# A change to a kernel

A Trainium2 kernel in raw Bass for eight cores. Each change is traced through the code before it is run; then its result is given, and at the end why.

## The inputs

From the reference program:

~~~python
D_MODEL = 1024
BATCH = 16
SEQ = 4096
DEPTH = 1
DEC_BATCH = 32
DEC_SEQ = 64
PAST_LEN = 4096
CHUNK = 64
D_MIX = D_MODEL
D_A = D_MIX // 2
D_B = D_MIX - D_A
D_IN = 2 * D_A + 3 * D_B
CONV_A_WIDTH = 31
CONV_B_WIDTH = 3
D_FF = -(-8 * D_MODEL // (3 * 256)) * 256
EPS = 1e-6
kernel_name = "hybrid_conformer_shortconv_stream_step"
def setup_inputs(seed: int = 0) -> dict:
    key = jax.random.key(seed)
    ks = jax.random.split(key, 20)
    n = jax.random.normal
    f32 = jnp.float32
    return {
        "x_prompt": n(ks[0], (BATCH, SEQ, D_MODEL), f32),
        "x_sample": n(ks[1], (DEC_BATCH, DEC_SEQ, D_MODEL), f32),
        "cache_conv_a": 0.5 * n(ks[2], (DEPTH, DEC_BATCH, CONV_A_WIDTH - 1, D_A), f32),
        "cache_conv_b": 0.5 * n(ks[3], (DEPTH, DEC_BATCH, CONV_B_WIDTH - 1, D_B), f32),
        "norm_mix_pre": 1.0 + 0.01 * n(ks[4], (DEPTH, D_MODEL), f32),
        "norm_mix_post": 1.0 + 0.01 * n(ks[5], (DEPTH, D_MODEL), f32),
        "w_in": n(ks[6], (DEPTH, D_MODEL, D_IN), f32) * D_MODEL ** -0.5,
        "conv_a_w": n(ks[7], (DEPTH, CONV_A_WIDTH, D_A), f32) * CONV_A_WIDTH ** -0.5,
        "conv_a_b": 0.01 * n(ks[8], (DEPTH, D_A), f32),
        "conv_a_ln_g": 1.0 + 0.01 * n(ks[9], (DEPTH, D_A), f32),
        "conv_a_ln_b": 0.01 * n(ks[10], (DEPTH, D_A), f32),
        "conv_b_w": n(ks[11], (DEPTH, CONV_B_WIDTH, D_B), f32) * CONV_B_WIDTH ** -0.5,
        "w_out": n(ks[12], (DEPTH, D_MIX, D_MODEL), f32) * D_MIX ** -0.5,
        "norm_ffn_pre": 1.0 + 0.01 * n(ks[13], (DEPTH, D_MODEL), f32),
        "norm_ffn_post": 1.0 + 0.01 * n(ks[14], (DEPTH, D_MODEL), f32),
        "w_gate_up": n(ks[15], (DEPTH, D_MODEL, 2 * D_FF), f32) * D_MODEL ** -0.5,
        "w_down": n(ks[16], (DEPTH, D_FF, D_MODEL), f32) * D_FF ** -0.5,
    }
~~~

## The kernel

This version passes the check below. Parts that the changes do not touch are left out, as marked.

~~~python
import numpy as np
import concourse.bass as bass
import concourse.mybir as mybir
from concourse.bass_utils import run_bass_kernel_spmd
F32 = mybir.dt.float32
BF16 = mybir.dt.bfloat16
AF = mybir.ActivationFunctionType
ALU = mybir.AluOpType
D = 1024
DA = 512
DB = 512
DIN = 2560
DFF = 2816
KA = 31
KB = 3
EPS = 1e-6
NDC = 8
NFC = 22
NPAR = 37
RING = 8
NTMP = 9
N_CORES = 8
E_ORDER = [0, 4, 1, 5, 2, 6, 3, 7, 12, 16, 8, 13, 17, 9, 14, 18, 10, 15, 19, 11]
class _Op:
    __slots__ = ("eng", "fn", "deps", "idx", "signal", "dma_slot", "dma_val", "waits", "sigval")
class Prog:
    ENGS = ("pe", "act", "dve", "pool", "sp")
    def __init__(self):
        self.ops = {e: [] for e in self.ENGS}
        self.lastw = {}
        self.readers = {}
        self.dma_cnt = {}
    def op(self, eng, fn, reads=(), writes=(), dma_slot=None):
        o = _Op()
        o.eng = eng
        o.fn = fn
        o.idx = len(self.ops[eng])
        o.signal = False
        deps = []
        for r in reads:
            w = self.lastw.get(r)
            if w is not None:
                deps.append(w)
        for r in writes:
            w = self.lastw.get(r)
            if w is not None:
                deps.append(w)
            deps.extend(self.readers.get(r, ()))
        o.deps = deps
        if dma_slot is not None:
            c = self.dma_cnt.get(dma_slot, 0) + 1
            self.dma_cnt[dma_slot] = c
            o.dma_slot = dma_slot
            o.dma_val = 16 * c
            tok = ("dma", dma_slot, 16 * c)
        else:
            o.dma_slot = None
            o.dma_val = 0
            tok = ("eng", eng, o.idx)
        for r in reads:
            self.readers.setdefault(r, []).append(tok)
        for r in writes:
            self.lastw[r] = tok
            self.readers[r] = []
        self.ops[eng].append(o)
        return o
    def finalize(self):
        for e in self.ENGS:
            seen = {}
            for o in self.ops[e]:
# ... lines 71 to 89 left out
                for de, di in need_eng.items():
                    seen[de] = di
                    waits.append(("eng", de, di))
                    self.ops[de][di].signal = True
                for slot, val in need_dma.items():
                    seen[("dma", slot)] = val
                    waits.append(("dma", slot, val))
                o.waits = waits
        for e in self.ENGS:
# ... lines 99 to 103 left out
    def emit_engine(self, e, eng, esem, dsem):
        for o in self.ops[e]:
            for w in o.waits:
                if w[0] == "eng":
                    eng.wait_ge(esem[w[1]], self.ops[w[1]][w[2]].sigval)
                else:
                    eng.wait_ge(dsem[w[1]], w[2])
            ins = o.fn(eng)
            if o.dma_slot is not None:
                ins.then_inc(dsem[o.dma_slot], 16)
            elif o.signal:
                ins.then_inc(esem[e], 1)
class _Psum:
    def __init__(self):
        self.held = [False] * 8
        self.stamp = [0] * 8
        self.clock = 0
    def alloc1(self):
        free = [b for b in range(8) if not self.held[b]]
        assert free, "out of PSUM banks"
        b = min(free, key=lambda k: self.stamp[k])
        self.held[b] = True
        return b
    def alloc_pair(self):
        free = [b for b in range(0, 8, 2) if not self.held[b] and not self.held[b + 1]]
        assert free, "out of PSUM bank pairs"
        b = min(free, key=lambda k: max(self.stamp[k], self.stamp[k + 1]))
        self.held[b] = self.held[b + 1] = True
        return b
    def release(self, *banks):
        for b in banks:
            assert self.held[b]
            self.held[b] = False
            self.clock += 1
            self.stamp[b] = self.clock
def build_program(NP, SEQ, NS, LS=64):
    assert SEQ % 512 == 0 and (NS * LS) % 128 == 0 and NS * (KA - 1) <= 128
    nc = bass.Bass("TRN2", target_bir_lowering=False)
    P = Prog()
    PS = _Psum()
    def din(name, shape, dt=F32):
        return nc.dram_tensor(name, list(shape), dt, kind="ExternalInput").ap()
    def dout(name, shape, dt=F32):
        return nc.dram_tensor(name, list(shape), dt, kind="ExternalOutput").ap()
# ... lines 148 to 171 left out
    ws_in = nc.dram_tensor("ws_in", [10, 128, 2048], BF16, kind="Internal").ap()
    ws_gu = nc.dram_tensor("ws_gu", [NFC, 128, 2048], BF16, kind="Internal").ap()
    ws_dn = nc.dram_tensor("ws_dn", [12, 128, 2048], BF16, kind="Internal").ap()
    from contextlib import ExitStack
    es = ExitStack()
    def sb(name, shape, dt=F32):
        return es.enter_context(nc.sbuf_tensor(name, list(shape), dt))
# ... lines 179 to 184 left out
    gb_t = [sb(f"gb{i}", [128, D]) for i in range(2)]
# ... lines 186 to 193 left out
    cv_ext = sb("cv_ext", [128, 4, 516])
# ... lines 195 to 203 left out
    ps = es.enter_context(nc.psum_tensor("ps", [128, 4096], F32))
    def bank(b, n=512):
        return ps[:, b * 512:b * 512 + n]
    cnt = {"tmp": 0, "st": 0, "st4": 0}
    tmp_pinned = set()
    def new_tmp(pin=False):
        while True:
            i = cnt["tmp"] % NTMP
            cnt["tmp"] += 1
            if i not in tmp_pinned:
                break
        if pin:
            tmp_pinned.add(i)
        return tmp_t[i], ("tmp", i)
    def new_st():
        i = cnt["st"] % 64
        cnt["st"] += 1
        return st[:, i:i + 1], ("st", i)
    def new_st4():
        i = cnt["st4"] % 16
        cnt["st4"] += 1
        return st4[:, 4 * i:4 * i + 4], ("st4", i)
# ... lines 226 to 244 left out
    ST_IN = [("act", 0), ("act", 1), ("h", 0), ("h", 1)]
    ncnv = {"in": 0, "gu": 0}
    late_stores = []
    LATE = [3]
    pending = []
    gpool = {"ap": [("act", 0), ("act", 1)], "pos": 0, "split": ["act"]}
    def set_pool(ap, split=None):
        gpool["ap"] = ap
        gpool["pos"] = 0
        gpool["split"] = split if split is not None else (["act", "act", "act", "pool"] if len(ap) == 4 else ["act"])
    def pool_of(kind, b):
        x = [("x", 2 * b.buf), ("x", 2 * b.buf + 1)]
        return {"pre": [("act", 0), ("act", 1)], "mid": x + [("act", 0)], "D": x + [("xnT", 0), ("xn", 0)]}[kind]
    stored = set()
    def cast_stage(rs):
        for item in list(pending):
            if rs is None or any(r in rs for r in item[0]):
                pending.remove(item)
                item[1]()
    def convert(kind, idx, slot, keep, pos):
# ... lines 265 to 273 left out
        src = w_in_v if kind == "in" else w_gu_v
# ... lines 275 to 288 left out
        def store():
            P.op("sp", lambda e: e.dma_start(out=ws[idx], in_=dst[:, :]),
                 reads=[dst_r] + outs, writes=[w], dma_slot=("wst", slot))
        def cast():
# ... lines 293 to 304 left out
            if keep:
                late_stores.append((slot, store))
                stored.add((kind, idx))
        if kind == "in" and idx < 4:
            cast()
        else:
            pending.append((srs, cast, slot, pos))
        return outs
    def free_slot(slot):
        while any(v[0] == slot for v in late_stores):
            late_stores.pop(0)[1]()
    def flush_stores():
        while late_stores:
            late_stores.pop(0)[1]()
    class Ring:
        def __init__(self, seq):
            self.seq = seq
            self.pos = 0
            self.used = 0
            self.next = 0
            self.extra = {}
            self.turn = {}
        def emit(self):
# ... lines 328 to 330 left out
            slot = n % RING
            if kind != "dn" and (kind, idx) not in stored:
                turn = self.turn.get(kind, {}).get(idx, 0)
                if kind == "gu":
                    self.turn.setdefault(kind, {})[idx] = turn + 1
                self.extra[n] = convert(kind, idx, slot, kind == "in" or turn >= (idx // 2 + 1) % 2, n)
            else:
                if kind != "gu":
                    flush_stores()
                free_slot(slot)
                src = {"in": ws_in, "gu": ws_gu, "dn": ws_dn}[kind][idx]
                cols = 1024 if kind == "dn" and idx % 6 == 5 else 2048
                parts = [("ringp", slot, dc) for dc in range(NDC)]
                P.op("sp", lambda e: e.dma_start(out=ring[slot][:, 0:cols], in_=src[:, 0:cols]),
                     reads=[("ws", kind, idx)], writes=[("ring", slot)] + parts, dma_slot=("ring", slot))
                self.extra[n] = parts
        def fill(self):
            while self.pos < min(self.used + RING, len(self.seq), self.limit):
                self.emit()
                if self.lag is not None:
                    for item in list(pending):
                        if item[3] <= self.pos - 1 - self.lag:
                            pending.remove(item)
                            item[1]()
        limit = 0
        lag = None
        def get(self, kind, idx):
            n = self.next
            assert self.seq[n] == (kind, idx), (self.seq[n], kind, idx)
            self.next += 1
            assert self.pos > n
            slot = n % RING
            for item in list(pending):
                if item[2] == slot:
                    pending.remove(item)
                    item[1]()
            return ring[slot], [("ring", slot)] + self.extra[n]
        def done(self, k):
            self.used += k
            self.fill()
    IN_COLS = [0, 512, 256, 768, 1536, 2048, 1024, 1792, 2304, 1280]
    P.op("sp", lambda e: e.dma_start(out=ident_f[:], in_=ident_in[:, :]), writes=["ident_f"], dma_slot="c0")
    pstage, pstage_r = new_tmp()
    P.op("sp", lambda e: e.dma_start(out=pstage[0:KA, :], in_=conv_a_w[:, :]), writes=[pstage_r], dma_slot="c2")
    P.op("sp", lambda e: e.dma_start(out=pstage[31:32, :], in_=conv_a_b[:, :]), writes=["ps1"], dma_slot="c3")
    P.op("sp", lambda e: e.dma_start(out=pstage[32:33, :], in_=ln_g[:, :]), writes=["ps2"], dma_slot="c4")
    P.op("sp", lambda e: e.dma_start(out=pstage[33:34, :], in_=ln_b[:, :]), writes=["ps3"], dma_slot="c5")
    P.op("sp", lambda e: e.dma_start(out=pstage[34:37, :], in_=conv_b_w[:, :]), writes=["ps4"], dma_slot="c6")
    gstage, gstage_r = new_tmp()
    for k, g in enumerate((g_pre1, g_pre2)):
        P.op("sp", lambda e, k=k, g=g: e.dma_start(out=gstage[k * NDC:(k + 1) * NDC, 0:128],
# ... lines 382 to 387 left out
    def load_gb():
        for i, g in enumerate((g_post1, g_post2)):
            P.op("act", lambda e, i=i, g=g: e.dma_start(out=gb_t[i][:], in_=g[0, :].partition_broadcast(128)),
                 writes=[("gb", i)], dma_slot=("c1", i))
    tb = PS.alloc1()
    def _ptr(e):
        ins = None
        for c in range(4):
            ins = e.transpose(out=bank(tb)[:, c * 64:c * 64 + NPAR], in_=pstage[0:NPAR, c * 128:(c + 1) * 128],
                              identity=ident_f[0:NPAR, 0:NPAR])
        ins = e.transpose(out=bank(tb)[:, 256:272], in_=gstage[0:16, 0:128], identity=ident_f[0:16, 0:16])
        return ins
    P.op("pe", _ptr, reads=[pstage_r, "ps1", "ps2", "ps3", "ps4", "ident_f", gstage_r, ("gs", 0), ("gs", 1)], writes=[("ps", tb)])
    P.op("dve", lambda e: e.tensor_copy(out=gT[:], in_=bank(tb)[:, 256:272]), reads=[("ps", tb)], writes=["gT"])
    P.op("dve", lambda e: e.tensor_copy(out=pT[:], in_=bank(tb)[:, 0:256].rearrange("p (c k) -> p c k", k=64)[:, 0:4, 0:NPAR]),
         reads=[("ps", tb)], writes=["pT"])
    P.op("dve", lambda e: e.tensor_scalar(out=pT[:, :, 0:KA], in0=pT[:, :, 0:KA], scalar1=0.5, scalar2=None, op0=ALU.mult),
         reads=["pT"], writes=["pT"])
    PS.release(tb)
    def prep_out(after):
        for q in range(2):
            P.op("pool", lambda e, q=q: e.dma_start(out=wo_sb[:, 4 * q:4 * q + 4, :], in_=w_out_v[:, 4 * q:4 * q + 4, :]),
                 reads=after, writes=[("wo", q)], dma_slot=("prep_out", q))
    def prep_dn(after):
        for half in range(2):
            for q in range(6):
                nfc = 4 if q < 5 else 2
                P.op("pool", lambda e, half=half, q=q, nfc=nfc: e.dma_start(
                    out=ws_dn_v[half * 6 + q, :, 0:nfc, :], in_=w_dn_v[:, 4 * q:4 * q + nfc, half * 512:(half + 1) * 512]),
                    reads=after, writes=[("ws", "dn", half * 6 + q)], dma_slot=("prep_dn", half * 6 + q))
    def rstd(ss, ss_r, n=1, en="pool"):
        r, r_r = new_st4()
        if en == "act":
# ... lines 421 to 423 left out
            return r, r_r
        t, t_r = new_st4()
        P.op("pool", lambda e: e.tensor_scalar(out=t[:, 0:n], in0=ss[:, 0:n], scalar1=EPS, scalar2=None, op0=ALU.add),
             reads=[ss_r], writes=[t_r])
        P.op("pool", lambda e: e.tensor_tensor(out=r[:, 0:n], in0=t[:, 0:n], in1=neghalf[:, 0:1].broadcast_to([128, n]), op=ALU.pow),
             reads=[t_r, "neghalf"], writes=[r_r])
        return r, r_r
    def norm_tr(xn, xn_r, dstT, dst_name, tt):
        b = PS.alloc1()
        pb = bank(b).bitcast(BF16)
        def _tr(e):
            ins = None
            for c in range(NDC):
                ins = e.transpose(out=pb[:, c * 128:(c + 1) * 128], in_=xn[:, c * 128:(c + 1) * 128], identity=ident_b[:])
            return ins
        P.op("pe", _tr, reads=[xn_r, "ident_b"], writes=[("ps", b)])
        P.op("act", lambda e: e.activation(out=dstT[:, :, tt * 128:(tt + 1) * 128],
                                           in_=pb.rearrange("p (c t) -> p c t", t=128), func=AF.Copy),
             reads=[("ps", b)], writes=[(dst_name, tt)])
        PS.release(b)
    def dma_tr(xn, xn_r, dstT, dst_name, tt):
        P.op("sp", lambda e: e.dma_start_transpose(out=dstT[:, :, tt * 128:(tt + 1) * 128], in_=xn),
             reads=[xn_r], writes=[(dst_name, tt)], dma_slot=("tr", dst_name, tt))
    class Blk:
        pass
    def make_blocks():
        blks = []
        for s in range(NP):
            nb = SEQ // 512
            for k in range(nb):
                b = Blk()
                b.kind = "p"
                b.nseg, b.L, b.TT = 1, 512, 4
                b.first, b.last = (k == 0), (k == nb - 1)
                b.seqs = [s]
                b.xrows = [x_p[s, k * 512 + t * 128:k * 512 + (t + 1) * 128, :] for t in range(4)]
                b.yrows = [y_p[s, k * 512 + t * 128:k * 512 + (t + 1) * 128, :] for t in range(4)]
                blks.append(b)
        xs = x_s.rearrange("s t d -> (s t) d")
        ys = y_s.rearrange("s t d -> (s t) d")
        spb = 512 // LS
        for k0 in range(0, NS, spb):
# ... lines 466 to 469 left out
            b.TT = b.nseg * LS // 128
            b.first, b.last = True, True
            b.seqs = list(range(k0, k0 + b.nseg))
            b.xrows = [xs[k0 * LS + t * 128:k0 * LS + (t + 1) * 128, :] for t in range(b.TT)]
            b.yrows = [ys[k0 * LS + t * 128:k0 * LS + (t + 1) * 128, :] for t in range(b.TT)]
            blks.append(b)
        for i, b in enumerate(blks):
            b.bi = i
# ... lines 478 to 485 left out
        return blks
    blocks = make_blocks()
    nblk = len(blocks)
    def aview(buf, c, b, lo, n, hist):
        w = hist + b.L
        v = buf[:, c, 0:b.nseg * w].rearrange("p (s l) -> p s l", s=b.nseg)
        return v[:, :, lo:lo + n]
    def nview(ap2d, b):
        return ap2d.rearrange("p (s l) -> p s l", s=b.nseg)
    def load_x(b, q="act"):
        for tt in range(b.TT):
            P.op(q, lambda e, tt=tt: e.dma_start(out=x_t[b.buf][:, tt, :], in_=b.xrows[tt]),
                 writes=[("x", b.buf, tt)], dma_slot=("x", q, b.buf, tt))
    def phase_hist(b):
        if not b.first:
            return
        if b.kind == "p":
            for c in range(4):
                P.op("pool", lambda e, c=c: e.memset(aview(a_ext, c, b, 0, KA - 1, KA - 1), 0.0), writes=[("ahist", c)])
                P.op("pool", lambda e, c=c: e.memset(aview(cv_ext, c, b, 0, KB - 1, KB - 1), 0.0), writes=[("bhist", c)])
            return
        s0, ns = b.seqs[0], b.nseg
        for (cache, K1, buf, hname) in ((cache_a, KA - 1, a_ext, "ahist"), (cache_b, KB - 1, cv_ext, "bhist")):
            stg, stg_r = b.cst[hname]
            rows = ns * K1
            tb1 = PS.alloc1()
            def _tr(e, stg=stg, rows=rows, tb1=tb1):
                ins = None
                for c in range(4):
                    ins = e.transpose(out=bank(tb1)[:, c * 128:c * 128 + rows], in_=stg[0:rows, c * 128:(c + 1) * 128],
                                      identity=ident_f[0:rows, 0:rows])
                return ins
# ... lines 518 to 520 left out
            for c in range(4):
                P.op("dve", lambda e, c=c, tb1=tb1, rows=rows, K1=K1, buf=buf, gain=gain: e.tensor_scalar(
                    out=aview(buf, c, b, 0, K1, K1),
                    in0=bank(tb1)[:, c * 128:c * 128 + rows].rearrange("p (s k) -> p s k", k=K1),
                    scalar1=gain, scalar2=None, op0=ALU.mult),
                    reads=[("ps", tb1)], writes=[(hname, c)])
            PS.release(tb1)
    def load_cache(b):
        if b.kind == "p":
            return
        s0, ns = b.seqs[0], b.nseg
        b.cst = {}
        for (cache, K1, hname) in ((cache_a, KA - 1, "ahist"), (cache_b, KB - 1, "bhist")):
            stg, stg_r = new_tmp(pin=True)
            b.cst[hname] = (stg, stg_r)
            P.op("act", lambda e, stg=stg, cache=cache, rows=ns * K1: e.dma_start(
                out=stg[0:rows, :], in_=cache[s0:s0 + ns].rearrange("s t c -> (s t) c")),
                writes=[stg_r], dma_slot=("cst", hname, b.bi))
    def phase0_sq(b):
        ss4, ss4_r = new_st4()
        for tt in range(b.TT):
            P.op("act", lambda e, tt=tt: e.activation(out=xn_t[tt], in_=x_t[b.buf][:, tt, :], func=AF.Square,
                                                      scale=1.0 / 32.0, accum_out=ss4[:, tt:tt + 1]),
                 reads=[("x", b.buf, tt)], writes=[ss4_r, ("xn", tt)])
        b.r4 = rstd(ss4, ss4_r, b.TT)
    def phase0_scale(b):
        r4, r4_r = b.r4
        for tt in range(b.TT):
            P.op("act", lambda e, tt=tt: e.activation(out=xn_t[tt], in_=x_t[b.buf][:, tt, :], func=AF.Copy,
                                                      scale=r4[:, tt:tt + 1]),
                 reads=[("x", b.buf, tt), r4_r], writes=[("xn", tt)])
    def phase0_tr(b):
        for tt in range(b.TT):
            if b.bi >= 2:
                dma_tr(xn_t[tt], ("xn", tt), b.xT, b.xTr, tt)
                continue
            norm_tr(xn_t[tt], ("xn", tt), b.xT, b.xTr, tt)
    def win_mm(b, piece, q):
        N = b.TT * 128
        bk = PS.alloc1()
        slot, srs = piece
        wv = slot.rearrange("p (dc e) -> p dc e", dc=NDC)
        def _mm(e):
            ins = None
            for dc in range(NDC):
                ins = e.matmul(out=bank(bk, N), lhsT=wv[:, dc, q * 128:(q + 1) * 128], rhs=b.xT[:, dc, 0:N],
                               start=(dc == 0), stop=(dc == NDC - 1))
            return ins
        P.op("pe", _mm, reads=srs + [(b.xTr, t) for t in range(b.TT)], writes=[("ps", bk)])
        return bk
    def p1_chunk(b, c, pv, pg, aux=None):
        N = b.TT * 128
        bv = win_mm(b, pv, c % 2)
        bg = win_mm(b, pg, c % 2)
        sg, sg_r = new_tmp()
        P.op("act", lambda e: e.activation(out=sg[:, 0:N], in_=bank(bg, N), func=AF.Tanh, scale=0.5),
             reads=[("ps", bg)], writes=[sg_r])
        if aux is None:
            dst, dst_r = aview(a_ext, c, b, KA - 1, b.L, KA - 1), [("abody", c)]
        else:
            dst, dst_r = aux[c]
        P.op("dve", lambda e: e.scalar_tensor_tensor(
            out=dst, in0=nview(sg[:, 0:N], b), scalar=1.0, in1=nview(bank(bv, N), b), op0=ALU.add, op1=ALU.mult),
            reads=[("ps", bv), sg_r], writes=dst_r)
        PS.release(bv, bg)
    def phaseA1p1(b):
        for c in range(4):
            if c % 2 == 0:
                pv, pg = W.get("in", c), W.get("in", c + 1)
            p1_chunk(b, c, pv, pg)
            if c % 2 == 1:
                W.done(2)
            yield
    def p2_get(g):
        return W.get("in", 4 + 3 * g), W.get("in", 5 + 3 * g), W.get("in", 6 + 3 * g)
    def p2_chunk(b, c, pieces, mid=None):
        N = b.TT * 128
# ... lines 598 to 600 left out
        bgc = win_mm(b, pc, q)
        if mid is not None:
            mid(c)
        bgb = win_mm(b, pg, q)
        vs, vs_r = new_tmp()
        P.op("act", lambda e: e.activation(out=vs[:, 0:N], in_=bank(bvv, N), func=AF.Copy),
             reads=[("ps", bvv)], writes=[vs_r])
        P.op("dve", lambda e: e.tensor_tensor(
            out=aview(cv_ext, c, b, KB - 1, b.L, KB - 1), in0=nview(bank(bgc, N), b), in1=nview(vs[:, 0:N], b), op=ALU.mult),
            reads=[("ps", bgc), vs_r], writes=[("bbody", c)])
        u, u_r = new_tmp()
        P.op("dve", lambda e: e.tensor_scalar(
            out=nview(u[:, 0:N], b), in0=aview(cv_ext, c, b, 0, b.L, KB - 1), scalar1=pT[:, c, 34:35], scalar2=None, op0=ALU.mult),
            reads=[("bbody", c), ("bhist", c), "pT"], writes=[u_r])
        for k in range(1, KB):
            P.op("dve", lambda e, k=k: e.scalar_tensor_tensor(
                out=nview(u[:, 0:N], b), in0=aview(cv_ext, c, b, k, b.L, KB - 1), scalar=pT[:, c, 34 + k:35 + k],
                in1=nview(u[:, 0:N], b), op0=ALU.mult, op1=ALU.add),
                reads=[("bbody", c), ("bhist", c), "pT", u_r], writes=[u_r])
        mh, mh_r = b.mh[c]
        P.op("dve", lambda e: e.tensor_tensor(out=mh[:, 0:N], in0=bank(bgb, N), in1=u[:, 0:N], op=ALU.mult),
             reads=[("ps", bgb), u_r], writes=[mh_r])
        PS.release(bgc, bvv, bgb)
    def phaseA1p2(b, mid=None):
        for c in range(4):
            if c % 2 == 0:
                pieces = p2_get(c // 2)
            p2_chunk(b, c, pieces, mid)
            if c % 2 == 1:
                W.done(3)
            yield
    def phase_conv(b, skew=3, pe=None, addkey=None):
        N = b.TT * 128
        acv = [nview(ac_t[:, c, 0:N], b) for c in range(4)]
        pe = pe or {}
        def first(c):
            P.op("act", lambda e: e.activation(out=acv[c], in_=aview(a_ext, c, b, 0, b.L, KA - 1), func=AF.Identity,
                                               scale=pT[:, c, 0:1], bias=pT[:, c, 31:32]),
                 reads=[("abody", c), ("ahist", c), "pT"], writes=[("ac", c)])
        def rest():
            order = [(k + skew * c - (len(pe[c][1]) if c == 0 and c in pe else 0), c, k) for c in range(4) for k in range(1 + (len(pe[c][1]) if c in pe else 0), KA)]
            order += [(addkey[c], c, None) for c in pe]
            for _, c, k in sorted(order, key=lambda v: v[0]):
                if k is None:
                    bk = pe[c][0]
                    P.op("dve", lambda e, c=c, bk=bk: e.tensor_tensor(out=ac_t[:, c, 0:N], in0=bank(bk, N), in1=ac_t[:, c, 0:N], op=ALU.add),
                         reads=[("ps", bk), ("ac", c)], writes=[("ac", c)])
                    PS.release(bk)
                else:
                    P.op("dve", lambda e, c=c, k=k: e.scalar_tensor_tensor(
                        out=acv[c], in0=aview(a_ext, c, b, k, b.L, KA - 1), scalar=pT[:, c, k:k + 1], in1=acv[c],
                        op0=ALU.mult, op1=ALU.add),
                        reads=[("abody", c), ("ahist", c), "pT", ("ac", c)], writes=[("ac", c)])
                yield
        return first, rest()
    def phase_tail(b, which, cs=range(4), en="pool"):
        buf, K1, body, hist = (a_ext, KA - 1, "abody", "ahist") if which == "a" else (cv_ext, KB - 1, "bbody", "bhist")
        if b.last:
            if which == "a":
                dst = na_p if b.kind == "p" else na_s
            else:
                dst = nb_p if b.kind == "p" else nb_s
            for si, s in enumerate(b.seqs):
                tb1 = PS.alloc1()
                def _t1(e, si=si, tb1=tb1):
                    ins = None
                    for c in range(4):
                        ins = e.transpose(out=bank(tb1)[0:K1, c * 128:(c + 1) * 128],
                                          in_=aview(buf, c, b, b.L, K1, K1)[:, si, :], identity=ident_f[:])
                    return ins
                P.op("pe", _t1, reads=[(body, c) for c in range(4)] + [(hist, c) for c in range(4)] + ["ident_f"],
                     writes=[("ps", tb1)])
                og, og_r = new_tmp()
                osc = 0.5 if which == "a" else 1.0
                P.op("act", lambda e, tb1=tb1, og=og, osc=osc: e.activation(out=og[0:K1, :], in_=bank(tb1)[0:K1, :], func=AF.Copy, scale=osc),
                     reads=[("ps", tb1)], writes=[og_r])
                PS.release(tb1)
                P.op("act", lambda e, s=s, og=og: e.dma_start(out=dst[s, :, :], in_=og[0:K1, :]),
                     reads=[og_r], writes=[("out", which, b.kind, s)], dma_slot=("o" + which, si))
        else:
            for c in cs:
                P.op(en, lambda e, c=c: e.tensor_copy(out=buf[:, c, 0:K1], in_=buf[:, c, b.L:b.L + K1]),
                     reads=[(body, c), (hist, c)], writes=[(hist, c)])
    def phase_ln(b):
        N = b.TT * 128
        def tadd(o, o_r, x, x_r, y, y_r):
            P.op("dve", lambda e: e.tensor_tensor(out=o, in0=x, in1=y, op=ALU.add), reads=[x_r, y_r], writes=[o_r])
        sqs = []
        for c in range(4):
            sq, sq_r = new_tmp(pin=True)
            P.op("act", lambda e, c=c, sq=sq: e.activation(out=sq[:, 0:N], in_=ac_t[:, c, 0:N], func=AF.Square),
                 reads=[("ac", c)], writes=[sq_r])
            sqs.append((sq[:, 0:N], sq_r))
        s0, s0_r = new_tmp(pin=True)
        s1, s1_r = new_tmp()
        tadd(s0[:, 0:N], s0_r, ac_t[:, 0, 0:N], ("ac", 0), ac_t[:, 1, 0:N], ("ac", 1))
        tadd(s1[:, 0:N], s1_r, ac_t[:, 2, 0:N], ("ac", 2), ac_t[:, 3, 0:N], ("ac", 3))
# ... lines 698 to 701 left out
        yield
        bm = PS.alloc_pair()
        be = bm + 1
        P.op("pe", lambda e: e.matmul(out=bank(bm, N), lhsT=ones_f[:], rhs=s0[:, 0:N], start=True, stop=True),
             reads=[s0_r, "ones_f"], writes=[("ps", bm)])
        P.op("pe", lambda e: e.matmul(out=bank(be, N), lhsT=ones_f[:], rhs=sqs[0][0], start=True, stop=True),
             reads=[sqs[0][1], "ones_f"], writes=[("ps", be)])
        for _, r in sqs:
            tmp_pinned.discard(r[1])
        tmp_pinned.discard(s0_r[1])
        msq, msq_r = new_tmp()
        P.op("act", lambda e: e.activation(out=msq[:, 0:N], in_=bank(bm, N), func=AF.Square), reads=[("ps", bm)], writes=[msq_r])
        rs, rs_r = new_tmp(pin=True)
        P.op("dve", lambda e: e.tensor_tensor(out=rs[:, 0:N], in0=bank(be, N), in1=msq[:, 0:N], op=ALU.subtract),
             reads=[("ps", be), msq_r], writes=[rs_r])
        PS.release(be)
        P.op("act", lambda e: e.activation(out=rs[:, 0:N], in_=rs[:, 0:N], func=AF.Ln, bias=eps_t[:, 0:1]),
             reads=[rs_r, "eps_t"], writes=[rs_r])
        P.op("act", lambda e: e.activation(out=rs[:, 0:N], in_=rs[:, 0:N], func=AF.Exp, scale=-0.5), reads=[rs_r], writes=[rs_r])
        yield
        for c in range(4):
            z, z_r = new_tmp()
            P.op("dve", lambda e, c=c, z=z: e.tensor_tensor(out=z[:, 0:N], in0=ac_t[:, c, 0:N], in1=bank(bm, N), op=ALU.subtract),
                 reads=[("ac", c), ("ps", bm)], writes=[z_r])
            P.op("dve", lambda e, z=z: e.tensor_tensor(out=z[:, 0:N], in0=z[:, 0:N], in1=rs[:, 0:N], op=ALU.mult),
                 reads=[z_r, rs_r], writes=[z_r])
            P.op("act", lambda e, c=c, z=z: e.activation(out=mixT[:, c, 0:N], in_=z[:, 0:N], func=AF.Silu,
                                                        scale=pT[:, c, 32:33], bias=pT[:, c, 33:34]),
                 reads=[z_r, "pT"], writes=[("mixT", c)])
            if c == 3:
                PS.release(bm)
                tmp_pinned.discard(rs_r[1])
            if c % 2 == 1:
                yield
    def hres(b, tt):
        return (b.hr, tt) if b.hr == "h" else b.hr + (tt,)
    yq = []
    def put_y():
        while yq:
            b, u = yq.pop(0)
            P.op("sp", lambda e, b=b, u=u: e.dma_start(out=b.yrows[u], in_=b.h[:, u, :]),
                 reads=[hres(b, u)], writes=[("out", "y", b.bi, u)], dma_slot=("y", u))
    def phaseB(b, en="pool"):
        T = {}
        def sa(tt):
            pb = PS.alloc_pair()
            def _mm(e):
                ins = None
                for half in range(2):
                    for cc in range(NDC):
                        m = mixT[:, cc, tt * 128:(tt + 1) * 128] if cc < 4 else b.mh[cc - 4][0][:, tt * 128:(tt + 1) * 128]
                        ins = e.matmul(out=bank(pb + half), lhsT=m, rhs=wo_sb[:, cc, half * 512:(half + 1) * 512],
                                       start=(cc == 0), stop=(cc == NDC - 1))
                return ins
# ... lines 756 to 762 left out
        def sb_(tt):
            pb, r, r_r = T[tt]
            P.op("dve", lambda e: e.scalar_tensor_tensor(
                out=b.h[:, tt, :], in0=bank(pb, 1024), scalar=r[:, 0:1], in1=gb_t[0][:], op0=ALU.mult, op1=ALU.mult),
                reads=[("ps", pb), ("ps", pb + 1), r_r, ("gb", 0)], writes=[hres(b, tt)])
            PS.release(pb, pb + 1)
            P.op("dve", lambda e: e.tensor_tensor(out=b.h[:, tt, :], in0=b.h[:, tt, :], in1=x_t[b.buf][:, tt, :], op=ALU.add),
                 reads=[hres(b, tt), ("x", b.buf, tt)], writes=[hres(b, tt)])
        def sc(tt):
            ss2, ss2_r = new_st()
            P.op("act", lambda e: e.activation(out=xn_t[tt], in_=b.h[:, tt, :], func=AF.Square,
                                               scale=1.0 / 32.0, accum_out=ss2),
                 reads=[hres(b, tt)], writes=[ss2_r, ("xn", tt)])
            T[tt] = rstd(ss2, ss2_r, 1, en)
        def sd(tt):
            r2, r2_r = T[tt]
            P.op("act", lambda e: e.activation(out=xn_t[tt], in_=b.h[:, tt, :], func=AF.Copy, scale=r2[:, 0:1]),
                 reads=[hres(b, tt), r2_r], writes=[("xn", tt)])
        if b.TT == 4:
            order = [(sa, 0), (sa, 1), (sb_, 0), (sa, 2), (sc, 0), (sb_, 1), (sc, 1), (sa, 3), (sb_, 2), (sd, 0),
# ... lines 783 to 786 left out
        for f, tt in order[:cut]:
            f(tt)
        return [lambda f=f, tt=tt: f(tt) for f, tt in order[cut:]]
    def hn_tr(b, tt):
        if tt < b.TT and b.bi >= 1:
            dma_tr(xn_t[tt], ("xn", tt), hnT, "hnT", tt)
        elif tt < b.TT:
            norm_tr(xn_t[tt], ("xn", tt), hnT, "hnT", tt)
    def phaseD(b):
        N = b.TT * 128
        for j in range(NFC):
            q = j % 2
            if q == 0:
                pg, pu = W.get("gu", j), W.get("gu", j + 1)
            pb = PS.alloc_pair()
            def _mm(e, pg=pg, pu=pu, pb=pb, q=q):
                ins = None
                for gu, pc in enumerate((pg, pu)):
                    wv = pc[0].rearrange("p (dc e) -> p dc e", dc=NDC)
                    for dc in range(NDC):
                        ins = e.matmul(out=bank(pb + gu, N), lhsT=wv[:, dc, q * 128:(q + 1) * 128], rhs=hnT[:, dc, 0:N],
                                       start=(dc == 0), stop=(dc == NDC - 1))
                return ins
            P.op("pe", _mm, reads=pg[1] + pu[1] + [("hnT", t) for t in range(b.TT)], writes=[("ps", pb), ("ps", pb + 1)])
            sg, sg_r = new_tmp()
            P.op("act", lambda e, pb=pb, sg=sg: e.activation(out=sg[:, 0:N], in_=bank(pb, N), func=AF.Silu),
                 reads=[("ps", pb)], writes=[sg_r])
            P.op("dve", lambda e, pb=pb, sg=sg, j=j: e.tensor_tensor(out=actT[:, j, 0:N], in0=bank(pb + 1, N), in1=sg[:, 0:N], op=ALU.mult),
                 reads=[("ps", pb + 1), sg_r], writes=[("actT", j)])
            PS.release(pb, pb + 1)
            if q == 1:
                W.done(2)
            yield
    def phaseE_half(b, half):
        banks = []
        for _ in range((b.TT + 1) // 2):
            p_ = PS.alloc_pair()
            banks += [p_, p_ + 1]
        for extra in banks[b.TT:]:
            PS.release(extra)
        banks = banks[:b.TT]
        for q in range(6):
            nfc = 4 if q < 5 else 2
            slot, srs = W.get("dn", half * 6 + q)
            sl = slot.rearrange("p (fc d) -> p fc d", fc=4)
            def _mm(e, q=q, nfc=nfc, sl=sl):
                ins = None
                for f in range(nfc):
                    fc = 4 * q + f
                    for tt in range(b.TT):
                        ins = e.matmul(out=bank(banks[tt]), lhsT=actT[:, fc, tt * 128:(tt + 1) * 128], rhs=sl[:, f, :],
                                       start=(fc == 0), stop=(fc == NFC - 1))
                return ins
            P.op("pe", _mm, reads=srs + [("actT", 4 * q + f) for f in range(nfc)],
                 writes=[("ps", bk) for bk in banks])
            W.done(1)
            yield
        ss, ss_r = new_st4()
        for tt in range(b.TT):
            jk, jk_r = new_tmp()
            P.op("act", lambda e, tt=tt, jk=jk: e.activation(out=jk[:], in_=bank(banks[tt]), func=AF.Square,
                                                            scale=1.0 / 32.0, accum_out=ss[:, tt:tt + 1]),
                 reads=[("ps", banks[tt])], writes=[ss_r, jk_r])
            if half == 0:
                P.op("act", lambda e, tt=tt: e.activation(out=cv_ext[:, tt, 2:514], in_=bank(banks[tt]), func=AF.Copy),
                     reads=[("ps", banks[tt]), ss_r], writes=[("bbody", tt)])
        if half == 0:
            b.ss0 = (ss, ss_r)
            PS.release(*banks)
        else:
            b.ebanks = banks
            s0, s0_r = b.ss0
            P.op("pool", lambda e: e.tensor_tensor(out=ss[:, 0:b.TT], in0=ss[:, 0:b.TT], in1=s0[:, 0:b.TT], op=ALU.add),
                 reads=[ss_r, s0_r], writes=[ss_r])
            b.er4 = rstd(ss, ss_r, b.TT)
    def phaseE_epi(b, allfirst=False):
        banks = b.ebanks
        r4, r4_r = b.er4
        ts = {}
        def stt(tt, half):
            t, t_r = new_tmp()
            r = r4[:, tt:tt + 1]
            if half == 0:
                P.op("dve", lambda e: e.scalar_tensor_tensor(
                    out=t[:], in0=cv_ext[:, tt, 2:514], scalar=r, in1=gb_t[1][:, 0:512], op0=ALU.mult, op1=ALU.mult),
                    reads=[("bbody", tt), r4_r, ("gb", 1)], writes=[t_r])
            else:
                P.op("dve", lambda e: e.scalar_tensor_tensor(
                    out=t[:], in0=bank(banks[tt]), scalar=r, in1=gb_t[1][:, 512:1024], op0=ALU.mult, op1=ALU.mult),
                    reads=[("ps", banks[tt]), r4_r, ("gb", 1)], writes=[t_r])
                PS.release(banks[tt])
            ts[tt, half] = (t, t_r)
        def add(tt, half):
            t, t_r = ts[tt, half]
            P.op("dve", lambda e: e.tensor_tensor(
                out=b.h[:, tt, half * 512:(half + 1) * 512], in0=b.h[:, tt, half * 512:(half + 1) * 512], in1=t[:], op=ALU.add),
                reads=[hres(b, tt), t_r], writes=[hres(b, tt)])
        if allfirst:
            for u in range(b.TT):
                stt(u, 1)
                tmp_pinned.add(ts[u, 1][1][1])
            yield
        for tt in range(0, b.TT, 2):
            if not allfirst:
                for u in (tt, tt + 1):
                    stt(u, 1)
                yield
            else:
                for u in (tt, tt + 1):
                    tmp_pinned.discard(ts[u, 1][1][1])
            for u in (tt, tt + 1):
                stt(u, 0)
                add(u, 1)
                add(u, 0)
                yq.append((b, u))
            if allfirst:
                put_y()
            yield
    def step(g, n=1):
        for _ in range(n):
            next(g, None)
    def drain(g):
        for _ in g:
            pass
    seq = [("in", k) for k in range(10)]
    for i in range(nblk):
        seq += [("gu", k) for k in range(NFC)] + [("dn", k) for k in range(12)]
        if i + 2 < nblk:
            seq += [("in", k) for k in range(10)]
    W = Ring(seq)
    none = iter(())
    NLATE = 2
    def run(fs):
        for f in fs:
            f()
    PET = {0: list(range(1, 9)), 3: list(range(1, 21))}
    def diag(c, k):
        n = k - 1
        if c == 0:
            return (mixT[:, 0:4, :].rearrange("p j t -> p (j t)").bitcast(F32)[:, n * 128:(n + 1) * 128],
                    [("mixT", n // 2), ("dg", c, k)])
        if n < 12:
            ap = actT[:, 16:22, :].rearrange("p j t -> p (j t)").bitcast(F32)
            return ap[:, n * 128:(n + 1) * 128], [("actT", 16 + n // 2), ("dg", c, k)]
        return gb_t[0][:, (n - 12) * 128:(n - 11) * 128], [("gb", 0), ("dg", c, k)]
    def build_diags():
        for c in PET:
            for k in PET[c]:
                ap, rs = diag(c, k)
                P.op("dve", lambda e, ap=ap, c=c, k=k: e.tensor_scalar(out=ap, in0=ident_f[:], scalar1=pT[:, c, k:k + 1], scalar2=None, op0=ALU.mult),
                     reads=["ident_f", "pT"], writes=[rs[1]])
    def pe_conv(bk, c, ks):
        def _mm(e):
            ins = None
            for k in ks:
                ins = e.matmul(out=bank(bk), lhsT=diag(c, k)[0], rhs=a_ext[:, c, k:k + 512],
                               start=(k == PET[c][0]), stop=(k == PET[c][-1]))
            return ins
        rs = [r for k in ks for r in diag(c, k)[1]]
        P.op("pe", _mm, reads=rs + [("abody", c), ("ahist", c)], writes=[("ps", bk)])
    def startup():
        b0, b1 = blocks[0], blocks[1]
        LATE[0] = 9
        load_x(b0, "sp")
# ... lines 951 to 962 left out
        flush_stores()
        pbk = {0: PS.alloc1(), 3: PS.alloc1()}
        first, conv = phase_conv(b0, 5, {c: (pbk[c], PET[c]) for c in PET}, {0: 18.5, 3: 99})
        P1 = [W.get("in", k) for k in range(4)]
        for c in range(4):
            p1_chunk(b0, c, P1[c // 2 * 2], P1[c // 2 * 2 + 1])
            first(c)
            step(conv, (4, 5, 7, 0)[c])
            if c == 2:
                phase0_sq(b1)
# ... lines 973 to 979 left out
        pe_conv(pbk[3], 3, PET[3][:10])
        step(conv, 31)
        aux = []
        for c in range(4):
            ap = h_t[:, c // 2, (c % 2) * 512:(c % 2) * 512 + 512]
            aux.append((nview(ap, b1), [("h", c // 2), ("hx", c)] if c % 2 == 0 else [("hx", c)]))
        for c in range(4):
            p1_chunk(b1, c, P1[c // 2 * 2], P1[c // 2 * 2 + 1], aux)
            step(conv, 4)
        prep_out([("actT", 8)])
        cast_stage(None)
# ... lines 991 to 994 left out
        for c in range(2):
            p2_chunk(b0, c, P2)
            phase_tail(b0, "b", [c], "dve")
            step(conv, 2)
        cast_stage(None)
        gpool["split"] = ["pool"]
        P2b = p2_get(1)
        for c in range(2, 4):
            p2_chunk(b0, c, P2b)
            phase_tail(b0, "b", [c], "dve")
            step(conv, 2)
        pe_conv(pbk[3], 3, PET[3][10:])
        load_gb()
# ... lines 1008 to 1010 left out
        flush_stores()
        drain(conv)
        phase_tail(b0, "a", range(4), "dve")
        ln = phase_ln(b0)
        step(ln, 2)
        for c in range(4):
            dst = aview(a_ext, c, b1, KA - 1, b1.L, KA - 1)
            P.op("dve", lambda e, dst=dst, c=c: e.tensor_copy(out=dst, in_=aux[c][0]),
                 reads=[("h", c // 2), ("hx", c)], writes=[("abody", c)])
        drain(ln)
        for c in range(2):
            p2_chunk(b1, c, P2)
        cast_stage(None)
        first, b1.conv = phase_conv(b1)
        for c in range(4):
            first(c)
        btail = phaseB(b0, "act")
        p2_chunk(b1, 2, P2b)
        run(btail)
        step(b1.conv, 3)
        p2_chunk(b1, 3, P2b)
        step(b1.conv, 3)
        LATE[0] = 3
        set_pool(pool_of("D", b0))
        W.done(3)
        W.lag = 3
        for tt in range(b0.TT):
            hn_tr(b0, tt)
        phase_tail(b1, "b")
    def driver():
        startup()
        epi = none
        for i in range(nblk):
            cur = blocks[i]
            b = blocks[i + 1] if i + 1 < nblk else None
            nb = blocks[i + 2] if i + 2 < nblk else None
            conv = b.conv if b is not None else none
            ln = none
            early = b is not None and nb is None
            late = i < NLATE
            if i < NLATE:
                cast_stage([("actT", j) for j in range(NFC)])
            if nb is not None and not late:
                load_x(nb)
            for j, _ in enumerate(phaseD(cur)):
                if b is not None and b.last and j == 3:
                    phase_tail(b, "b")
                if b is None:
                    step(epi)
                step(conv, 8 if early else ((2 if j < 8 else 4) if i == 0 else 4))
                if early and j >= 16:
                    if j == 16:
                        drain(conv)
                        phase_tail(b, "a")
                        ln = phase_ln(b)
                    step(ln)
                if nb is not None and late and j == 17:
                    cast_stage(None)
                    flush_stores()
                    load_x(nb, "sp")
                if nb is not None and j == (20 if late else 7):
                    phase0_sq(nb)
                if nb is not None and not late and j == 13:
                    phase0_scale(nb)
                if nb is not None and not late and j == 15:
                    phase0_tr(nb)
            set_pool(pool_of("pre", cur))
            for j, _ in enumerate(phaseE_half(cur, 0)):
                step(conv, 7 if i == 0 else 4)
                if nb is not None and late and j == 0:
                    phase0_scale(nb)
                if nb is not None and late and j == 3:
                    phase0_tr(nb)
            drain(conv)
            if b is not None and not early:
                if not b.last:
                    phase_tail(b, "a")
                ln = phase_ln(b)
            if early:
                drain(ln)
                run(phaseB(b))
            for j, _ in enumerate(phaseE_half(cur, 1)):
                if j >= 1:
                    step(ln)
                if early and j >= 3 and j - 3 < b.TT:
                    hn_tr(b, j - 3)
                if b is not None and not early and b.last and j == 3:
                    phase_tail(b, "a")
                if nb is not None and j == 3:
                    load_cache(nb)
            drain(ln)
            epi = phaseE_epi(cur, nb is None)
            if nb is None:
                step(epi)
                if b is None:
                    drain(epi)
                    put_y()
                continue
            for _ in phaseA1p1(nb):
                step(epi)
                step(ln)
            drain(epi)
            drain(ln)
            phase_hist(nb)
            first, nb.conv = phase_conv(nb)
            for c in range(4):
                first(c)
            put_y()
            btail = phaseB(b)
            set_pool(pool_of("mid", b))
            for c, _ in enumerate(phaseA1p2(nb)):
                if c == 0:
                    run(btail)
                    for tt in range(4):
                        hn_tr(b, tt)
                step(nb.conv, (0, 2, 3, 3)[c])
                if c == 2:
                    set_pool(pool_of("D", b))
            if not nb.last:
                phase_tail(nb, "b")
    driver()
    out_res = [r for r in P.lastw if isinstance(r, tuple) and r and r[0] == "out"]
    P.op("sp", lambda e: e.nop(), reads=out_res)
    P.finalize()
    dma_slots = list(P.dma_cnt.keys())
    esem = {e: es.enter_context(nc.semaphore(f"sem_{e}")) for e in Prog.ENGS}
    dsem = {s: es.enter_context(nc.semaphore(f"dsem_{i}")) for i, s in enumerate(dma_slots)}
    with nc.Block() as block:
        @block.tensor
        def _(e):
            P.emit_engine("pe", e, esem, dsem)
        @block.scalar
        def _(e):
            P.emit_engine("act", e, esem, dsem)
        @block.vector
        def _(e):
            P.emit_engine("dve", e, esem, dsem)
        @block.gpsimd
        def _(e):
            P.emit_engine("pool", e, esem, dsem)
        @block.sync
        def _(e):
            P.emit_engine("sp", e, esem, dsem)
    es.close()
    return nc
def make_in_maps(n_cores, inputs, NP, NS):
    f = lambda a: np.ascontiguousarray(np.asarray(a, dtype=np.float32))
    ident = np.eye(128, dtype=np.float32)
    maps = []
    for c in range(n_cores):
        m = {
            "x_p": f(inputs["x_prompt"][c * NP:(c + 1) * NP]),
            "x_s": f(inputs["x_sample"][c * NS:(c + 1) * NS]),
            "cache_a": f(inputs["cache_conv_a"][0, c * NS:(c + 1) * NS]),
            "cache_b": f(inputs["cache_conv_b"][0, c * NS:(c + 1) * NS]),
            "g_pre1": f(inputs["norm_mix_pre"]),
            "g_post1": f(inputs["norm_mix_post"]),
            "g_pre2": f(inputs["norm_ffn_pre"]),
            "g_post2": f(inputs["norm_ffn_post"]),
            "w_in": f(inputs["w_in"][0]),
            "w_out": f(inputs["w_out"][0]),
# ... lines 1172 to 1179 left out
        }
        maps.append(m)
    return maps
def gather(results, n_cores):
    cat = lambda k: np.concatenate([np.asarray(results[c][k], dtype=np.float32) for c in range(n_cores)], axis=0)
    return (cat("y_p"), cat("y_s"), cat("na_p")[None], cat("nb_p")[None], cat("na_s")[None], cat("nb_s")[None])
def kernel(**inputs):
    B, SEQ = inputs["x_prompt"].shape[0], inputs["x_prompt"].shape[1]
    BS, LS = inputs["x_sample"].shape[0], inputs["x_sample"].shape[1]
    NP, NS = B // N_CORES, BS // N_CORES
    nc = build_program(NP, SEQ, NS, LS)
    in_maps = make_in_maps(N_CORES, inputs, NP, NS)
    res = run_bass_kernel_spmd(nc, in_maps, core_ids=list(range(N_CORES)))
    return gather(res.results, N_CORES)
~~~

## The check

Each version is built for the chip and then run in the instruction-level simulator with its race detector on. The run must end, and the outputs must be finite and agree with the reference within bounds. A version can fail by a data race, a semaphore race, a deadlock, NaN or inf, wrong values, a read of memory that it has not written, or a refusal by the build. The simulator fills memory that was never written with NaN and refuses most reads of bytes that still belong to an earlier tile.

## Change 1, to the kernel above

~~~diff
--- before.py
+++ after.py
@@ -850,6 +850,21 @@
             if half == 0:
                 P.op("act", lambda e, tt=tt: e.activation(out=cv_ext[:, tt, 2:514], in_=bank(banks[tt]), func=AF.Copy),
                      reads=[("ps", banks[tt]), ss_r], writes=[("bbody", tt)])
+        if b is blocks[-1]:
+            if half == 0:
+                b.fg = {}
+            for tt in range(b.TT):
+                if half == 0:
+                    src, src_r = cv_ext[:, tt, 2:514], ("bbody", tt)
+                else:
+                    src, src_r = bank(banks[tt]), ("ps", banks[tt])
+                t, t_r = new_tmp(pin=True)
+                P.op("dve", lambda e, src=src, t=t: e.tensor_tensor(
+                    out=t[:], in0=src, in1=gb_t[1][:, half * 512:half * 512 + 512], op=ALU.mult),
+                    reads=[src_r, ("gb", 1)], writes=[t_r])
+                b.fg[tt, half] = (t, t_r)
+            if half == 1:
+                PS.release(*banks)
         if half == 0:
             b.ss0 = (ss, ss_r)
             PS.release(*banks)
@@ -899,9 +914,18 @@
                 add(u, 1)
                 add(u, 0)
                 yq.append((b, u))
-            if allfirst:
-                put_y()
             yield
+    def final_epi(b):
+        r4, r4_r = b.er4
+        for tt in range(b.TT):
+            for half in (1, 0):
+                t, t_r = b.fg[tt, half]
+                hv = b.h[:, tt, half * 512:(half + 1) * 512]
+                P.op("dve", lambda e, t=t, hv=hv, tt=tt: e.scalar_tensor_tensor(
+                    out=hv, in0=t[:], scalar=r4[:, tt:tt + 1], in1=hv, op0=ALU.mult, op1=ALU.add),
+                    reads=[t_r, r4_r, hres(b, tt)], writes=[hres(b, tt)])
+            yq.append((b, tt))
+            put_y()
     def step(g, n=1):
         for _ in range(n):
             next(g, None)
@@ -1057,6 +1081,8 @@
                     phase_tail(b, "b")
                 if b is None:
                     step(epi)
+                    if j in (8, 12):
+                        put_y()
                 step(conv, 8 if early else ((2 if j < 8 else 4) if i == 0 else 4))
                 if early and j >= 16:
                     if j == 16:
@@ -1092,19 +1118,20 @@
             for j, _ in enumerate(phaseE_half(cur, 1)):
                 if j >= 1:
                     step(ln)
-                if early and j >= 3 and j - 3 < b.TT:
-                    hn_tr(b, j - 3)
+                if early and j == 1:
+                    for tt in range(b.TT):
+                        hn_tr(b, tt)
                 if b is not None and not early and b.last and j == 3:
                     phase_tail(b, "a")
                 if nb is not None and j == 3:
                     load_cache(nb)
             drain(ln)
+            if b is None:
+                final_epi(cur)
+                continue
             epi = phaseE_epi(cur, nb is None)
             if nb is None:
                 step(epi)
-                if b is None:
-                    drain(epi)
-                    put_y()
                 continue
             for _ in phaseA1p1(nb):
                 step(epi)
@@ -1123,7 +1150,7 @@
                     run(btail)
                     for tt in range(4):
                         hn_tr(b, tt)
-                step(nb.conv, (0, 2, 3, 3)[c])
+                step(nb.conv, 0 if nb is blocks[-1] else (0, 2, 3, 3)[c])
                 if c == 2:
                     set_pool(pool_of("D", b))
             if not nb.last:
~~~

### Trace

1. The hunks in order.
- `phaseE_half`: for the last block, adds DVE products of the down projection with `gb_t[1]` into pinned tmp tiles. Half 0 reads `cv_ext`, half 1 reads the PSUM banks, and the banks are then released.
- `phaseE_epi` loses `put_y()`; `final_epi` is new and touches `b.h`, `er4`, `fg` and `yq`.
- Driver, phase D with `b is None`: `put_y()` at j 8 and 12.
- Driver, half 1: all `hn_tr` move from j 3.. to j 1.
- Driver, tail: `final_epi(cur)` replaces the drained `epi`.
- A1p2: conv steps become 0 when `nb` is the last block.

2. Sizes. NP = 16/8 = 2 and SEQ = 4096 give 8 blocks per prompt, so blocks 0..15. NS = 4 and LS = 64 give 256 sample rows. `b.nseg` is set in a left-out part of `make_blocks`. The guard `b.TT = b.nseg * LS // 128` with four sequences gives TT = 2 for block 16. That is `blocks[-1]`, assuming the left-out part does not reorder.

3. Can `new_tmp(pin=True)` run out of its 9 slots? At i = 16, epi(15) still holds four pins at first. The trip tt = 0 discards two and the trip tt = 2 discards two, at phase D steps j = 0 and j = 1. Half 0 then takes two jk tiles and pins two, and half 1 does the same. That is 4 pins of 9, and even TT = 4 would give 8 of 9. The loop always finds a slot.

4. Are the lambdas bound rightly? `src` and `t` are defaults. `half` is the parameter of that generator call, so it is fixed per call. `tt` is not used inside the lambda. In `final_epi`, `t`, `hv` and `tt` are defaults and `r4` is per call. All bound.

5. Who writes the half 0 source? The ACT Copy writes `cv_ext[:, tt, 2:514]` under `("bbody", tt)`, and the DVE product reads `src_r = ("bbody", tt)`, so a wait on ACT follows. `("gb", 1)` comes from `load_gb`. The output is an fp32 SBUF tile of 512 columns, and both inputs are 512 wide. Legal and ordered.

6. Half 1, block 16, TT = 2. One pair is allocated, say banks p and p+1. The PE op for q = 5 has `writes=[("ps", bk) for bk in banks]`. ACT then has, for tt = 0 and 1, `in_=bank(banks[tt]), func=AF.Square`, with `reads=[("ps", banks[tt])], writes=[ss_r, jk_r]`. The new DVE op for tt has `in0=src` with src = `bank(banks[tt])`, `reads=[src_r, ("gb", 1)], writes=[t_r]`. Is there an order between the ACT Square and the DVE product on bank p?

7. The printed `op` takes, for a read, only `self.lastw.get(r)`. For `("ps", p)` that is the PE token. Readers are added as dependencies only for a write. So both the Square and the product depend on the same PE op, and neither on the other through the bank.

8. Could the tmp slot order them by accident? Half 0 consumes slots m, m+1 (jk) and m+2, m+3 (pinned). Half 1 takes m+4, m+5 (jk) and m+6, m+7 (t). These are eight different slots modulo 9, so t shares none with the half 1 jk tiles. The earlier users of m+6 and m+7 belong to phase D: an ACT Silu writes them and a DVE product reads them, long before. The `gb` read refers to an old DMA. The product neither reads `ss_r` nor anything made from it.

9. The printed body of `finalize` is partly left out. Its visible lines place waits from `need_eng` and `need_dma`; no extra order between readers is visible. DVE is free at that point: for the last block `step(ln)` acts on `none`, and its half 0 work ended earlier. When the last matmul completes, the ACT Square of bank p and the DVE product of bank p start together over all 128 partitions.

10. Is a read against a read harmless? The Trainium skill's PSUM page says no: ScalarE-read with VectorE-read on one bank and quadrant raises `PSUM_COLLISION`, and the colliding readers mostly get wrong data. Was there such a pair before? The old half 1 consumer `stt(tt, 1)` reads `r4_r`, which comes from `ss` through Pool, so it followed the Square. In `phaseD`, ACT reads pb and DVE pb+1. In `phase_ln`, DVE reads bm only after `rs`, which depends on the ACT Square of bm. The new pair removes exactly that chain, because its purpose is to multiply before rstd is known.

11. Bank release in half 1: `PS.release(*banks)` runs once there, and the other release is under `half == 0`. The old release sat in `stt`, which is not called for block 16. No double release.

12. Does `final_epi` compute the same value? t = e·g, then h = t·r4 + h for each half, and `er4` is the rstd of the summed ss. It equals the old sum up to rounding. `out` and `in1` are the same view elementwise, SBUF, fp32. Each `put_y` store reads `hres(b, tt)` after both writes.

13. Do delayed stores of block 15 lose data? epi(15) appends its four units by j = 1, and `put_y()` at j = 8 emits them. No line between writes block 15's h: phase D writes tmp, `actT` and ring slots. Block 16's h is already live beside it. The `("y", u)` counts rise in SP order, and the final nop reads all the out tokens. The call at j = 12 finds an empty queue.

14. `hn_tr` at j = 1: for block 16, `dma_tr` on SP reads `("xn", tt)`, written in `run(phaseB(b))` before half 1 begins. Its write of `("hnT", tt)` takes the readers from phase D of block 15 as dependencies. Both transposes are on one queue. Every dependency points backwards in emission order, so no wait cycle arises.

15. Conv with 0 early steps: the unrolled taps for block 16 are 4·30 = 120. At i = 15, 8 steps for each j 0..15 give 128, and `drain(conv)` at j = 16 precedes `phase_tail(b, "a")` and `phase_ln`. `first(c)` has already written `ac`. Complete.

16. Weighing: tmp capacity, values, stores, transposes and conv counts all close. What remains is the half 1 pair, ACT Square and DVE product reading bank p (then p+1) with only the PE wait in common. Nothing orders them and they start together. The forecast is a PSUM bank conflict, reported as a race; the doubt is whether the detector counts two reads of one bank.

Verdict before the run: it fails with a data race (chance of passing: 30 in 100).

### Result

The version failed with a data race.

~~~text
PsumBankConflict: PSUM bank conflict (core 0): DVE READ(ps) and the earlier Activation READ(ps) both use PSUM bank 4, partitions 0-31, and nothing orders them: the earlier instruction is Activation instruction #1634 and engine DVE is only synchronized with Activation instructions through #1633.
Prior Instruction I-19118 : ACT Activation out=[dt.float32@tmp0_set:[[512, 128], [1, 512]], dt.float32@st4_set+16:[[64, 128], [1, 1]]] in=[dt.float32@ps_set+2048:[[4096, 128], [1, 512]], 0, 0.03125, 0] func=ActivationFunctionType.Square  update:S[sem_act]++1
Current Instruction I-26641 : DVE TensorTensor out=[dt.float32@tmp2_set:[[512, 128], [1, 512]]] in=[dt.float32@ps_set+2048:[[4096, 128], [1, 512]], dt.float32@gb1_set+512:[[1024, 128], [1, 512]]] op=AluOpType.mult  update:S[sem_dve]++1
~~~

## Trying a fix

Step 10 found it. The prior Activation #1634 is the half 1 Square for tt = 0 (bank 4, junk output `tmp0`); the DVE product into `tmp2` reads the same bank, synchronized only through #1633. A key written by each Square orders its product without delaying the Pool sum.

~~~diff
--- before.py
+++ after.py
@@ -847,5 +847,5 @@
             P.op("act", lambda e, tt=tt, jk=jk: e.activation(out=jk[:], in_=bank(banks[tt]), func=AF.Square,
                                                             scale=1.0 / 32.0, accum_out=ss[:, tt:tt + 1]),
-                 reads=[("ps", banks[tt])], writes=[ss_r, jk_r])
+                 reads=[("ps", banks[tt])], writes=[ss_r, jk_r, ("sq", tt)])
             if half == 0:
                 P.op("act", lambda e, tt=tt: e.activation(out=cv_ext[:, tt, 2:514], in_=bank(banks[tt]), func=AF.Copy),
@@ -862,5 +862,5 @@
                 P.op("dve", lambda e, src=src, t=t: e.tensor_tensor(
                     out=t[:], in0=src, in1=gb_t[1][:, half * 512:half * 512 + 512], op=ALU.mult),
-                    reads=[src_r, ("gb", 1)], writes=[t_r])
+                    reads=[src_r, ("gb", 1), ("sq", tt)], writes=[t_r])
                 b.fg[tt, half] = (t, t_r)
             if half == 1:
~~~

Each product now waits for the Square of its own tt, so ACT and DVE no longer share a bank; Square tt = 1 uses bank 5 while product tt = 0 reads bank 4. The added key makes the half 1 Square wait for the half 0 product, which is earlier in emission, so no cycle arises. No tile or bank count changes. What remains is a fault hidden behind the first, in the delayed stores or the earlier transposes, which seems unlikely. Chance of passing: 90 in 100.

The patched version passed the check.

The run confirms that a wait of each product on the Square of its own tt closes the conflict and that no second fault stops the check; no chip ran it. The patch cures the fault. It orders a little more: half 0 products already followed their Squares through the Copy, and half 1 Squares now wait for half 0 products. The product still does not wait for the rstd, so the change keeps its purpose.

## Why change 1 failed

The rule is on the Trainium skill's PSUM page: two engines may not access one bank and quadrant unordered, even to read. Before the change `stt(tt, 1)` read `r4_r`, computed on Pool from `ss`, so it followed the Squares. By the same page a chip could be harmed too: overlapping ScalarE and VectorE reads raise `PSUM_COLLISION` and mostly return wrong data (not run).

The trace in hindsight. The forecast was right. Steps 6 to 8 decided it, and they hold: one common PE token, and eight distinct tmp slots that give no accidental order. The message agrees with the slots: the Square writes `tmp0` (m+4) and the product `tmp2` (m+6). Recounted: 16 prompt blocks, TT = 2, 4·30 = 120 taps against 8·16 = 128 steps, four pins of nine.

The doubt in step 16, whether the detector counts two reads, is settled: it does. Step 9 rested on left-out lines of `finalize`; the message confirms that no wait is added between the two reads. Its "start together" is likely, since the message shows missing order and not timing. Steps 2 and 13 lean on left-out lines of `make_blocks`.

To carry over. When a change lets a consumer read a PSUM bank before a result that it used to wait for, list every other engine that accesses the bank in the same quadrants and find what orders the two accesses. A tracker that orders reads only after the last writer supplies none for a ScalarE and VectorE pair.
